# A change to a kernel

A Trainium2 kernel in raw Bass. Each change is traced through the code before it is run; then its result is given, and at the end why.

## The inputs

From the reference program:

~~~python
D_MODEL = 1024
BATCH = 1
SEQ = 256
DEPTH = 2
N_META = 16
D_RNN = D_MODEL
LRU_HEADS = 16
LRU_HEAD_DIM = D_RNN // LRU_HEADS
CONV_A = 4
LRU_C = 8.0
D_CONV = D_MODEL
CONV_B = 3
N_GROUPS = 4
EXPERTS_PER_GROUP = 8
N_EXPERTS = N_GROUPS * EXPERTS_PER_GROUP
TOP_K = 2
D_EXPERT = D_MODEL // 2
BLK = 128
N_MIXERS = 2
N_A_LAYERS = (DEPTH + 1) // 2
N_B_LAYERS = DEPTH // 2
ALPHA = (2.0 * DEPTH) ** 0.25
BETA = (8.0 * DEPTH) ** -0.25
LN_EPS = 1e-5
SSM_GROUP = 16
N_GROUPS_2 = D_MODEL // SSM_GROUP
SSM_STATE = 64
DT_MIN = 1e-3
DT_MAX = 1e-1
N_HEADS = 8
QK_NOPE = 128
QK_ROPE = 64
V_HEAD = 128
Q_LORA = 384
KV_LORA = 256
ROPE_THETA = 10000.0
Q_BLOCK = 128
SM_SCALE = (QK_NOPE + QK_ROPE) ** -0.5
NEG_INF = -1e30
D_FF = 4 * D_MODEL
N_A_LAYERS_2 = DEPTH // 2
N_B_LAYERS_2 = DEPTH - N_A_LAYERS_2
DN_ALPHA = (2 * DEPTH) ** 0.25
DN_BETA = (8 * DEPTH) ** -0.25
RMS_EPS = 1e-6
_drawn_inputs = setup_inputs
def setup_inputs(seed=0):
    out = dict(first_inputs(seed))
    for name, value in second_inputs(seed + 1).items():
        if name != "x":
            out[name + "_2"] = value
    return out
def setup_inputs(seed=0):
    import zlib
    import numpy as np
    out = dict(_drawn_inputs(seed))
    spreads = {}
    factors = {'lru_conv_b': 3.752,
     'lru_b_a': 8.0,
     'lru_b_i': 8.0,
     'moe_b_group': 8.0,
     'moe_b_expert': 7.02,
     'ssm_lam_re_2': 64.0,
     'ssm_lam_im_2': 45.768,
     'ssm_log_dt_2': 46.848,
     'ssm_b_re_2': 63.936,
     'ssm_b_im_2': 64.0,
     'ssm_c_re_2': 64.0,
     'ssm_c_im_2': 64.0,
     'kv_norm_g_2': 8.0,
     'q_norm_g_2': 8.0}
    for name, (base, spread) in spreads.items():
        noise = np.random.default_rng([zlib.crc32(name.encode()), seed]).standard_normal(out[name].shape)
        drawn = base * np.exp(spread * noise) if base else spread * noise
        out[name] = __import__('jax').numpy.asarray(drawn.astype(out[name].dtype))
    for name, factor in factors.items():
        out[name] = (out[name] * factor).astype(out[name].dtype)
    return out
~~~

## The kernel

This version passes the check below. Parts that the changes do not touch are left out, as marked.

~~~python
from contextlib import ExitStack
import math
import numpy as np
import concourse.bass as bass
from concourse import mybir
F32 = mybir.dt.float32
I32 = mybir.dt.int32
U32 = mybir.dt.uint32
ALU = mybir.AluOpType
ACT = mybir.ActivationFunctionType
AX = mybir.AxisListType
P = 128
D = 1024
DC = D // P
NMETA = 16
SEQ = 256
T = NMETA + SEQ
BLOCKS = [(0, NMETA), (NMETA, P), (NMETA + P, P)]
ALPHA = 4.0 ** 0.25
LN_EPS = 1e-5
RMS_EPS = 1e-6
NG, EPG = 4, 8
NE = NG * EPG
DE = D // 2
CAP = 32
ROUND_ROWS = NE * CAP
MAX_ROUNDS = -(-T // CAP)
SLOT = 4096
NSLOT = 6
# ... lines 30 to 43 left out
SG, SC, SS = 64, 16, 64
# ... lines 45 to 51 left out
BIG = 1.0e30
# ... lines 53 to 58 left out
def first_and_second_block(nc, a, out):
    tab_dram = nc.dram_tensor("s5_tables", [3, P, SLOT], F32).ap()
    ctx = ExitStack()
    with ctx:
# ... lines 63 to 69 left out
        def share(kind, counts):
            total = 0
            for name, n in counts:
                shared[name], base[name] = kind, total
                total += n
        for kind in ("var", "sd", "normed"):
            share(kind, [(f"{n}_{kind}", len(b)) for n, b in ln_blocks.items()])
        for kind in ("turned", "hT"):
            share(kind, [(f"x_{kind}", 6)] + [(f"{n}_{kind}", 2 * len(b)) for n, b in ln_blocks.items()])
        share("mixed", [(f"{n}_mixed", len(b)) for n, b in ln_blocks.items() if n.startswith("mix")])
        share("piece", [(f"{n}_piece", 7 if n.startswith("mlp") else 1) for n in ln_blocks if not n.startswith("ffn")])
        share("products", [(f"{n}_products", 7) for n in ("s5", "mlp0", "mla", "mlp1")])
        share("sums", [(f"{n}_sums", k) for n, k in (("s5", 2), ("mlp0", 8), ("mla", 2), ("mlp1", 8))])
        for kind in ("gate_up", "silu", "hidT_ready", "down", "y_ready", "weights_in_slots", "combined"):
            share(kind, [(f"{kind}{l}", NE) for l in range(2)])
        share("one_hots", [(f"one_hots{l}", NGRP + 1) for l in range(2)])
        share("rows_picked", [(f"rows_picked{l}", NE) for l in range(2)])
# ... lines 87 to 93 stand in the diff
        share("ff_weights", [("sc_weights", SC_UNITS - 1), ("glu_weights", GLU_UNITS)] + [(f"ff_weights{l}", 8) for l in range(2)])
        share("ff_tokens", [("sc_tokens", 1), ("glu_tokens", 1)] + [(f"ff_tokens{l}", 1) for l in range(2)])
        share("dve_constants", [("par_ready", 1), ("lam", 1), ("soft", 1), ("p_half", 1), ("p_theta", 1), ("s5_coef", 1),
                                ("s5_x", 4), ("s5_same", 1), ("s5_shift", 1), ("s5_d", 1), ("maps_ready", 1),
                                ("rot_turns", 1), ("sel_ready", 1), ("s5_u_dve", 2), ("angles", 1)])
        share("act_constants", [("lam_exp", 1), ("p_dt", 1), ("p_tanh", 1), ("p_sin", 4), ("rot_abs", 1), ("rot_ready", 3), ("s5_u_act", 2), ("glu_sig", 4), ("a_tab", 3),
# ... lines 100 to 111 left out
        def S(name):
            name = shared.get(name, name)
            if name not in sems:
                sems[name] = nc.alloc_semaphore(name)
            return sems[name]
        def nth(name, count):
            return S(name), base.get(name, 0) + count
# ... lines 119 to 122 left out
        tmp_a = sb("tmp_a", [P, D])
        rowb = sb("rowb", [P, D])
        multi = sb("multi", [P, 3072])
        ident = sb("ident", [P, P])
        ones = sb("ones", [P, P])
        before = sb("before", [P, P])
# ... lines 129 to 131 left out
        iota_e = sb("iota_e", [P, P])
# ... lines 133 to 135 left out
        first_rows = sb("first_rows", [P, 1])
# ... lines 137 to 141 left out
        choices = sb("choices", [P, 3, 4])
        slots_left = sb("slots_left", [P, 3, 2])
# ... lines 144 to 148 left out
        ps = ctx.enter_context(nc.psum_tensor("ps", [P, 8, 512], F32))
# ... lines 150 to 163 left out
        one_hot = rowb[:, 0:3 * P].rearrange("p (b s) -> p b s", b=3)
        meta_w = [rowb[:, 384 + 64 * b:448 + 64 * b].rearrange("p (q t) -> p q t", q=4) for b in range(2)]
        silu = [rowb[:, 512 + 128 * b:640 + 128 * b] for b in range(2)]
        hid = [rowb[:, 768 + 128 * b:896 + 128 * b] for b in range(2)]
        quad_sum, meta_quads = rowb[:, 0:NMETA], multi[:, 2048:3072]
        y_out = [multi[:, 2048 + 256 * b:2304 + 256 * b] for b in range(2)]
        hidT = [multi[:, 2560 + 128 * b:2688 + 128 * b] for b in range(2)]
# ... lines 171 to 178 left out
        lw, lo = a["lru_w_in"][0], a["lru_w_out"][0]
# ... lines 180 to 215 left out
        place, turn, at = {}, {}, 0
        turns = [0] * NSLOT
        holder = [None] * NSLOT
        free_when = {}
        expert_slots, expert_turn, expert_free, expert_order = {}, {}, {}, {}
        def place_experts(l):
# ... lines 222 to 228 left out
            for e in range(NE):
                for kind in ("gate", "up", "down"):
                    if e == EXTRA or (e, kind) == (EARLY, "down"):
                        expert_slots[l, e, kind] = None
                        continue
                    turned = e if e < EXTRA else e - 1
                    s = sets[turned % 2][kind]
                    expert_slots[l, e, kind] = s
                    expert_turn[l, e, kind], turns[s] = turns[s], turns[s] + 1
                    expert_free[l, e, kind] = holder[s]
                    holder[s] = (("down" if kind == "down" else "gate_up") + str(l), e + 1)
        for name, _, over in plan:
            if name.startswith("experts"):
                place_experts(int(name[-1]))
                at += NSLOT // 2
            else:
                s = at % NSLOT
                place[name], turn[name] = s, turns[s]
                free_when[name], holder[s] = holder[s], over
                turns[s] += 1
                at += 1
# ... lines 250 to 266 left out
        def pair_part(j, first, n=1):
            bank, at = next((pair_bank[j % 4][i], row.index(first)) for i, row in enumerate(((2, 6, 1, 3), (4, 5, 7))) if first in row)
# ... lines 269 to 272 left out
        def first_sums(p_):
            at = (2048, 5120)[p_] if p_ < 2 else 8192 + 4096 * (p_ % 2)
# ... lines 275 to 328 left out
        HC = TC // 2
# ... lines 330 to 351 left out
        def sc_part(u, first, n=1):
# ... lines 353 to 362 left out
        xT = [region(DC * CAP * b, DC, CAP) for b in range(2)]
# ... lines 364 to 464 left out
        def by_row(x):
            return x.rearrange("p (i r) -> p r i", r=4)
        def picked_by_row(c, n):
            return ps[:, 6, 0:2 * P].rearrange("p (i c) -> p c i", c=DC)[:, c:c + n, :]
# ... lines 469 to 564 left out
        def _(pool):
            step = [0]
            def link(ins):
                step[0] += 1
                ins.then_inc(S("pool_step"), 1)
                pool.wait_ge(*nth("pool_step", step[0]))
# ... lines 571 to 583 left out
            for l in range(2):
# ... lines 585 to 588 left out
                pool.dma_start(b_route[0:1, l, 0:NG], a["moe_b_group"][l:l + 1, :]).then_inc(S("route_loaded"), 16)
# ... lines 590 to 651 left out
            for g in range(DC + 1):
                if g < DC:
# ... lines 654 to 658 left out
                    nc.gpsimd.tensor_tensor(v[:, 1], p1[:, 1], p2[:, 0], ALU.subtract).then_inc(S("s5_v"), 1)
# ... lines 660 to 675 left out
        def _(pe):
# ... lines 677 to 690 left out
            def project(name, c, bank, t0, n, sem_):
# ... lines 692 to 736 left out
            def rows_by_products(n, ready, first=4, order=((1, 0), (2, 0), (1, 1), (2, 1), (6, 0), (5, 0), (6, 1), (5, 1))):
                for i, j in order + ((3, 0), (3, 1), (7, 0), (7, 1), (4, 0), (4, 1)):
                    if i == 1:
                        slot_wait(pe, f"{pieces_of[n]}{j}")
                        pe.wait_ge(*nth(ready, (first, 8)[j]))
# ... lines 742 to 749 left out
                        mm.then_inc(S(f"{n}_piece"), 1)
            def gate_up(x, bank, gu, chunks=range(DC)):
                for k in chunks:
                    for q in range(4):
                        mm = pe.matmul(ps[32 * q:32 * q + 32, bank, 0:256].rearrange("p (u n) -> p u n", u=2),
                                       x[:, k, :], gu[:, k, :, P * q:P * q + P], start=(k == 0), stop=(k == DC - 1))
                return mm
            def pair(g):
                return ring[:, g:g + 2, :].rearrange("p u (k n) -> p k u n", k=DC)
            def down(hT_, bank, halves):
                for k in range(4):
                    w = halves[k // 2].rearrange("p (k n) -> p k n", k=2)
                    for q in range(4):
                        mm = pe.matmul(ps[32 * q:32 * q + 32, bank, 0:256], hT_[:, 32 * k:32 * k + 32],
# ... lines 764 to 767 left out
            def dispatch(blocks, bank):
                for k in range(DC):
                    at = CAP * k
# ... lines 771 to 775 left out
            def pick_rows(l, blocks, e):
                for i, b in enumerate(blocks):
                    m = BLOCKS[b][1]
                    for q in range(4):
                        mm = pe.matmul(ps[32 * q:32 * q + 32, 6, 0:2 * P], one_hot[0:m, i, CAP * (e % GROUP):CAP * (e % GROUP) + CAP],
                                       hres[0:m, b, 2 * P * q:2 * P * q + 2 * P], start=(i == 0), stop=(i == len(blocks) - 1),
                                       skip_group_check=True)
                mm.then_inc(S(f"rows_picked{l}"), 1)
# ... lines 784 to 838 left out
            def keep_busy(n):
                for _ in range(n):
                    pe.matmul(ps[:, 5, 0:288], before[:, :], w_route[:, 1, :, :].rearrange("p k n -> p (k n)"), start=True, stop=True)
            def moe(l):
                blocks = moe_blocks[l]
                nb = len(blocks)
                def logits(i):
                    b = blocks[i]
                    t0, m = BLOCKS[b]
                    out_ = ps[0:m, 7, 36 * i:36 * i + 36]
                    for k in range(DC):
                        pe.matmul(out_, hT[:, k, t0:t0 + m], w_route[:, l, k, :], start=(k == 0 and b == 1), stop=False,
                                  skip_group_check=True)
                    return pe.matmul(out_, ones[0:1, 0:m], b_route[0:1, l, :], start=False, stop=(i == nb - 1),
                                     skip_group_check=True)
# ... lines 854 to 856 left out
                for i in range(nb):
                    transposes(f"mix{l}", blocks, f"mix{l}_normed", only=i)
                    if blocks[i] >= 1:
                        if blocks[i] == 1:
                            keep_busy(2 if l == 0 else 4)
                            pe.wait_ge(*nth(f"mix{l}_var", nb))
                        pe.wait_ge(*nth(f"mix{l}_hT", 2 * i + 2))
                        mm = logits(i)
                    if blocks[i] == 1:
                        if l == 0:
# ... lines 867 to 886 stand in the diff
                    for i, b in enumerate(blocks):
                        m = BLOCKS[b][1]
                        at = BLOCKS[b][0] - (0 if l == 0 else NMETA)
                        mm = pe.transpose(ps[0:4, 7, at:at + m], choices[0:m, i, :], ident[0:m, 0:m])
                    mm.then_inc(S(f"choices_turned{l}"), 1)
# ... lines 892 to 906 left out
                for e in range(NE):
                    b = e % 2
                    pe.wait_ge(*nth(f"xT_ready{l}", 1 if e == 0 else e + 2))
# ... lines 910 to 913 left out
                    if gate_ is None:
                        pe.wait_ge(*nth(f"extra_gu{l}", 32))
                        gu = extra_gu[l].rearrange("p (u k n) -> p k u n", u=2, k=DC)
                    else:
                        for kind in ("gate", "up"):
                            pe.wait_ge(loaded[expert_slots[l, e, kind]], (expert_turn[l, e, kind] + 1) * 16)
                        gu = pair(gate_)
                    if e >= 2:
                        pe.wait_ge(*nth(f"y_ready{l}", e - 1))
                    if e == 0:
# ... lines 924 to 932 stand in the diff
                        spread_choices()
                        rounds = pe.value_load(rounds_i[0:1, l:l + 1], min_val=1, max_val=MAX_ROUNDS)
                    if e >= 2:
                        weigh_in(e - 1)
                    if e in KEEP_AT:
                        keep_rows(KEEP_AT.index(e) + 1)
                    if 1 <= e and e + 1 < NE:
                        pe.wait_ge(*nth(f"one_hots{l}", (e + 1) // GROUP + 2))
# ... lines 941 to 944 left out
                        pe.wait_ge(*nth(f"xT_ready{l}", e + 2))
                        pick_rows(l, blocks, e + 1)
                    pe.wait_ge(*nth(f"hidT_ready{l}", e + 1))
# ... lines 948 to 950 left out
                    elif e == EXTRA:
                        pe.wait_ge(*nth("extra_down", 16 * (l + 1)))
                        last = halves_of(extra_down[l])
                    else:
# ... lines 955 to 960 stand in the diff
                    if l == 0 and e == META_AT:
                        pe.wait_ge(*nth("xT_ready0", META_AT + 3))
                        for c in range(DC):
                            mm = pe.transpose(ps[:, 6, NMETA * c:NMETA * c + NMETA], hres[0:NMETA, 0, P * c:P * c + P], ident[0:NMETA, 0:NMETA])
# ... lines 965 to 972 left out
                with pe.If(rounds > 1):
                    pe.wait_ge(*nth(f"y_ready{l}", NE))
                    with pe.Fori(1, rounds) as r:
                        with pe.Fori(0, NE) as e:
                            n = (r - 1) * NE + e
                            pe.wait_ge(*nth(f"more_slots{l}", n + 1))
                            dispatch(blocks, 6).then_inc(S(f"more_dispatched{l}"), 1)
                            pe.wait_ge(*nth(f"more_xT{l}", n + 1))
                            pe.wait_ge(*nth(f"more_loaded{l}", (n + 1) * 48))
                            gate_up(xT[0], 4, pair(0)).then_inc(S(f"more_gate_up{l}"), 1)
                            pe.wait_ge(*nth(f"more_hidT{l}", n + 1))
                            down(hidT[0], 4, halves_of(ring[:, 2, :])).then_inc(S(f"more_used{l}"), 1)
# ... lines 985 to 1052 left out
            pe.matmul(ps[:, 4, 0:NTAIL], ones[:, :], meta_acc[:, 0, :], start=True, stop=True).then_inc(S("meta_summed"), 1)
# ... lines 1054 to 1069 left out
            pe.matmul(ps[:, 5, 0:NTAIL], ones[:, :], meta_acc[:, 1, :], start=True, stop=True).then_inc(S("meta_squared"), 1)
# ... lines 1071 to 1375 left out
        def _(act):
            A = nc.scalar.activation
            step = [0]
            def link(ins):
                step[0] += 1
                ins.then_inc(S("act_step"), 1)
                act.wait_ge(*nth("act_step", step[0]))
            def evac_turned(n, blocks, bank=0, only=None):
                for i, b in enumerate(blocks):
# ... lines 1385 to 1387 left out
                    for h in range(2):
                        j = 2 * i + h
                        act.wait_ge(*nth(f"{n}_turned", j + 1))
                        if n == "ffn1":
                            A(hT[:, 4 * h:4 * h + 4, NMETA:T].rearrange("p m (k c) -> p m k c", k=CHUNK)[:, :, :, 32 * i:32 * i + 32],
                              ps[:, bank + j % 2, :].rearrange("p (m c k) -> p m k c", m=4, k=CHUNK), ACT.Copy).then_inc(S(f"{n}_hT"), 1)
# ... lines 1394 to 1449 left out
            def moe(l):
                blocks = moe_blocks[l]
# ... lines 1452 to 1462 left out
                evac_turned(f"mix{l}", blocks, only=nb - 1)
                act.wait_ge(*nth(f"glog{l}", 1))
                rt = tmp_a[:, :]
                A(rt[:, 16:16 + 4 * nb], rt[:, 0:4 * nb], ACT.Exp).then_inc(S(f"gexp{l}"), 1)
                act.wait_ge(*nth(f"vdiff{l}", 1))
                A(rt[:, 36:36 + nb], rt[:, 32:32 + nb], ACT.Exp).then_inc(S(f"vexp{l}"), 1)
                for e in range(NE):
                    b = e % 2
                    act.wait_ge(*nth(f"gate_up{l}", e + 1))
                    A(silu[b], ps[:, 4 + b, 0:P], ACT.Silu).then_inc(S(f"silu{l}"), 1)
                    if e == 0:
                        act.wait_ge(*nth(f"choices_turned{l}", 1))
                        A(flat[:, 0:nt], ps[0:4, 7, 0:nt], ACT.Copy).then_inc(S(f"choices_flat{l}"), 1)
                    if e == 1:
                        act.wait_ge(*nth(f"choices_spread{l}", 1))
                        A(spread[:, :, 0:nt], ps[:, 0:4, 0:nt], ACT.Copy).then_inc(S(f"spread_out{l}"), 1)
# ... lines 1479 to 1486 left out
                with act.If(rounds > 1):
                    with act.Fori(1, rounds) as r:
                        with act.Fori(0, NE) as e:
# ... lines 1490 to 1494 left out
                            A(silu[0], ps[:, 4, 0:P], ACT.Silu).then_inc(S(f"more_silu{l}"), 1)
# ... lines 1496 to 1579 left out
            for b in range(2):
                for i, (bank, n, full, dst) in enumerate(((2, KVL, KVL + ROPE, ckv), (4, QL, QL, cq))):
                    act.wait_ge(*nth("latent", 2 * b + i + 1))
                    A(dst[:, b, :], ps[:, bank + b, 0:full], ACT.Copy).then_inc(S("latent_out"), 1)
# ... lines 1584 to 1634 left out
        def _(dve):
            V = nc.vector
            step = [0]
            def link(ins):
                step[0] += 1
                ins.then_inc(S("dve_step"), 1)
                dve.wait_ge(*nth("dve_step", step[0]))
# ... lines 1642 to 1705 left out
            def mix_norm(n):
                blocks = ln_blocks[n]
# ... lines 1708 to 1715 left out
            def one_hots(l, slots):
                nb = len(moe_blocks[l])
                for i in range(nb):
                    ins = V.tensor_scalar(one_hot[:, i, slots], iota_e[:, slots], slots_left[:, i, 0:1], None, ALU.is_equal)
                link(ins)
                for i in range(nb):
                    ins = V.scalar_tensor_tensor(out=one_hot[:, i, slots], in0=iota_e[:, slots], scalar=slots_left[:, i, 1:2],
                                                 in1=one_hot[:, i, slots], op0=ALU.is_equal, op1=ALU.add)
                ins.then_inc(S(f"one_hots{l}"), 1)
            def next_one_hots(l, g):
                nb = len(moe_blocks[l])
                dve.wait_ge(*nth(f"rows_picked{l}", GROUP * g))
                link(V.tensor_scalar(slots_left[:, 0:nb, :], slots_left[:, 0:nb, :], float(-P), None, ALU.add))
                one_hots(l, slice(0, P))
            def slot_weights(l, e):
                nt = T if l == 0 else SEQ
                w, u, at = weights_t[e % 2][:, 0:nt], weights_u[:, 0:nt], slot_ids[:, e:e + 1]
# ... lines 1733 to 1736 left out
                V.scalar_tensor_tensor(out=w, in0=spread[:, 0, 0:nt], scalar=at, in1=spread[:, 2, 0:nt], op0=ALU.is_equal, op1=ALU.mult)
                link(V.scalar_tensor_tensor(out=u, in0=spread[:, 1, 0:nt], scalar=at, in1=spread[:, 3, 0:nt],
                                            op0=ALU.is_equal, op1=ALU.mult))
                ins = V.tensor_tensor(w, w, u, ALU.add)
                if l == 0:
                    link(ins)
# ... lines 1743 to 1751 stand in the diff
                    return t[:, at:at + 2 * nb * w].rearrange("p (k b w) -> p k b w", k=2, b=nb)
# ... lines 1753 to 1766 stand in the diff
                def down_from(w):
                    return from_end[:, NE - w:NE].unsqueeze(1).to_broadcast([P, nb, w])
                for r in range(4):
# ... lines 1770 to 1781 stand in the diff
                    V.scalar_tensor_tensor(out=em[:, j].rearrange("p (g e) -> p g e", g=NG),
                                           in0=pen[:, j].unsqueeze(2).to_broadcast([P, NG, EPG]), scalar=-BIG,
# ... lines 1784 to 1804 stand in the diff
                link(V.tensor_tensor(cmp8, wide(rk, MAX_ROUNDS - 1, 2 * nb),
                                     marks[:, :].unsqueeze(1).to_broadcast([P, 2 * nb, MAX_ROUNDS - 1]), ALU.is_ge))
                link(V.tensor_reduce(p2, cmp8, AX.X, ALU.add))
# ... lines 1808 to 1837 stand in the diff
                return pre[0:SG, i, :]
            def prep_coef():
                dve.wait_ge(*nth("p_dt", 1))
                link(V.tensor_scalar(pr(3), lr, dt, None, ALU.mult))
# ... lines 1842 to 1909 left out
            def prep_input(k):
                if k == 0:
                    dve.wait_ge(*nth("prep_out", 5))
                def wide(t):
                    return t.unsqueeze(2).to_broadcast([P, SG, SC])
# ... lines 1915 to 1926 left out
                def wide(t):
                    return t.unsqueeze(2).to_broadcast([P, ST, SC])
# ... lines 1929 to 1939 left out
            def s5_constants(e):
# ... lines 1941 to 1944 left out
                for n in TURNS_AT.get(e, ()):
# ... lines 1946 to 1955 left out
                    elif n in (10, 11):
                        dve.wait_ge(*nth("prep_turned", n + 1))
                        for h in range(2):
                            r = slice(64 * h, 64 * h + 64)
                            ins = V.tensor_copy(tab_t[r, 16 * (n - 10):16 * (n - 10) + 16, 3 * SC:4 * SC],
                                                ps[r, 6, :].rearrange("p (t e c) -> p t e c", t=16, e=2)[:, :, h, :])
                        ins.then_inc(S("prep_out"), 1)
# ... lines 1963 to 1971 left out
                if e == 16:
# ... lines 1973 to 1975 left out
                    V.tensor_copy(spread_ch.rearrange("p (e k c) -> p e k c", e=2, k=4),
                                  same_ch.rearrange("p (e c) -> p e c", e=2).unsqueeze(2).to_broadcast([P, 2, 4, SC])).then_inc(S("s5_same"), 1)
                if e == 17:
                    link(V.memset(shifted, 0.0))
                    for k in range(1, 4):
                        ins = V.tensor_copy(shifted[:, k - 1, :].rearrange("p (e n) -> p e n", e=2)[:, :, 0:64 - SC * k],
                                            ident[:, :].rearrange("p (e n) -> p e n", e=2)[:, :, SC * k:64])
                    ins.then_inc(S("s5_shift"), 1)
# ... lines 1984 to 1988 left out
            def rotations(e):
                iota_w = iota_c.unsqueeze(1).to_broadcast([P, ST, NCH])
                def wide(i):
                    return phase[:, i, :].unsqueeze(2).to_broadcast([P, ST, NCH])
# ... lines 1993 to 2009 left out
                if e == 13:
# ... lines 2011 to 2016 left out
                    for k in range(CHUNK):
                        ins = V.tensor_copy(eight[:, k, :, k, :], fold_ch.rearrange("p (e c) -> p e c", e=2))
                    ins.then_inc(S("sel_ready"), 1)
            def moe(l):
                blocks = moe_blocks[l]
                mix_norm(f"mix{l}")
                route(l)
                for e in range(NE):
                    b = e % 2
                    if e >= 2:
# ... lines 2027 to 2038 stand in the diff
                            slot_weights(l, first)
                    dve.wait_ge(*nth(f"down{l}", e + 1))
                    V.tensor_copy(y_out[b], ps[:, 4 + b, 0:256]).then_inc(S(f"y_ready{l}"), 1)
# ... lines 2042 to 2048 left out
                with dve.If(rounds > 1):
                    nb, nt = len(blocks), T if l == 0 else SEQ
                    w, u, at = weights_t[0][:, 0:nt], weights_u[:, 0:nt], slot_ids[:, NE:NE + 1]
                    dve.wait_ge(*nth(f"combined{l}", NE))
                    V.tensor_scalar(slots_left[:, 0:nb, :], slots_left[:, 0:nb, :], float(-P), None, ALU.add)
                    V.tensor_scalar(at, slot_ids[:, 0:1], float(ROUND_ROWS), None, ALU.add).then_inc(S(f"more_at{l}"), 1)
                    with dve.Fori(1, rounds) as r:
                        with dve.Fori(0, NE) as e:
                            n = (r - 1) * NE + e
                            dve.wait_ge(*nth(f"more_at{l}", n + 1))
                            for i in range(nb):
                                ins = V.tensor_scalar(one_hot[:, i, 0:CAP], iota_e[:, 0:CAP], slots_left[:, i, 0:1], None, ALU.is_equal)
                            ins.then_inc(S(f"more_firsts{l}"), 1)
                            dve.wait_ge(*nth(f"more_firsts{l}", n + 1))
                            for i in range(nb):
                                ins = V.scalar_tensor_tensor(out=one_hot[:, i, 0:CAP], in0=iota_e[:, 0:CAP], scalar=slots_left[:, i, 1:2],
                                                             in1=one_hot[:, i, 0:CAP], op0=ALU.is_equal, op1=ALU.add)
                            ins.then_inc(S(f"more_slots{l}"), 1)
                            V.scalar_tensor_tensor(out=w, in0=spread[:, 0, 0:nt], scalar=at, in1=spread[:, 2, 0:nt],
                                                   op0=ALU.is_equal, op1=ALU.mult)
                            V.scalar_tensor_tensor(out=u, in0=spread[:, 1, 0:nt], scalar=at, in1=spread[:, 3, 0:nt],
                                                   op0=ALU.is_equal, op1=ALU.mult).then_inc(S(f"more_halves{l}"), 1)
# ... lines 2071 to 2077 left out
                            V.tensor_tensor(hid[0], silu[0], ps[:, 4, P:2 * P], ALU.mult).then_inc(S(f"more_hid{l}"), 1)
                            dve.wait_ge(*nth(f"more_hid{l}", n + 1))
                            V.transpose(hidT[0].rearrange("p (r s) -> p r s", r=4), by_row(hid[0])).then_inc(S(f"more_hidT{l}"), 1)
# ... lines 2081 to 2083 left out
                            V.tensor_scalar(at, at, float(CAP), None, ALU.add).then_inc(S(f"more_at{l}"), 1)
# ... lines 2085 to 2087 left out
                if l == 0:
                    V_x = meta_x.rearrange("p (q h) t -> p h q t", h=2)
                    tail = slice(NMETA - NTAIL, NMETA)
                    for h in range(2):
                        ins = V.scalar_tensor_tensor(out=V_x[:, h], in0=meta_h[:, :, :].rearrange("p (q h) t -> p h q t", h=2)[:, h, :, tail],
# ... lines 2093 to 2095 left out
                    V.tensor_reduce(meta_acc[:, 0, :], meta_x.rearrange("p c t -> p t c"), AX.X, ALU.add).then_inc(S("meta_sum"), 1)
                for i, b in enumerate((1, 2)):
# ... lines 2098 to 2107 left out
                    if l == 0 and i == 0:
# ... lines 2109 to 2113 left out
                        V.tensor_reduce(meta_acc[:, 1, :], meta_x.rearrange("p c t -> p t c"), AX.X, ALU.add).then_inc(S("meta_square"), 1)
# ... lines 2115 to 2134 left out
            ins.then_inc(S("ident"), 1)
# ... lines 2136 to 2183 left out
            for m in range(DC):
# ... lines 2185 to 2191 left out
                ins.then_inc(S("lru_conv"), 1)
# ... lines 2193 to 2197 left out
            V.tensor_scalar(quad_sum, iota_e[:, 0:NMETA], slot_ids[:, NE:NE + 1], None, ALU.is_equal).then_inc(S("quad_sum"), 1)
# ... lines 2199 to 2220 left out
            def sc_joined(u):
# ... lines 2222 to 2228 left out
                V.tensor_tensor(both[:, :, HC:TC], one(sc_u[:, 1]), two_(sc_part(u, 4, 2)), ALU.add).then_inc(S("sc_joined"), 1)
# ... lines 2230 to 2516 left out
~~~

## The check

Each version is built for the chip and then run in the instruction-level simulator with its race detector on. The run must end, and the outputs must be finite and agree with the reference within bounds. A version can fail by a data race, a semaphore race, a deadlock, NaN or inf, wrong values, a read of memory that it has not written, or a refusal by the build. The simulator fills memory that was never written with NaN and refuses most reads of bytes that still belong to an earlier tile. The race detector takes semaphore waits and drains, with what follows from them, as order. Queue order serves between TensorE's matmuls and transposes, except in the row-tile case below; on another engine it does not order a compute instruction's write after an earlier compute instruction's read, whatever the distance. It also counts as data races, when nothing orders them, two engines on one PSUM bank and 32-partition quadrant, reads included; two matmuls from different row tiles of one tiling mode into one bank and quadrant; and two Pool instructions in which different Q7 cores both read or both write the same 16 partitions, the cores being counted from each operand's start partition. A wait on an engine's compute instruction covers its earlier compute instructions. Most reads of SBUF or PSUM bytes last written under another tensor's name are refused, padding included.

## Change 1, to the kernel above

~~~diff
--- before.py
+++ after.py
@@ -87,7 +87,7 @@
         share("xT_ready", [(f"xT_ready{l}", NE + 1) for l in range(2)])
         for kind in ("logits", "choice", "ranks", "totals", "glog", "gexp", "vdiff", "vexp", "choices_ready",
                      "choices_turned", "choices_flat", "choices_spread", "spread_out", "rounds_known"):
-            share(kind, [(f"{kind}{l}", 1) for l in range(2)])
+            share(kind, [(f"{kind}{l}", 2 if kind in ("choice", "ranks") else 1) for l in range(2)])
         share("masked", [(f"masked{l}", 3 - l) for l in range(2)])
         for kind in ("ff_pair", "ff_copied", "ff_sq"):
             share(kind, [(f"{kind}{l}", NPAIR) for l in range(2)])
@@ -867,20 +867,24 @@
                             logits(0)
                         keep_busy(0 if l == 0 else 1)
                 mm.then_inc(S(f"logits{l}"), 1)
-                keep_busy(8 if l == 0 else 7)
+                def running_ranks(out_, o, w):
+                    for d_ in range(nb):
+                        mm = pe.matmul(out_[:, w * d_:w * nb], (before if d_ == 0 else ones)[:, :], o[:, 0:w * (nb - d_)],
+                                       start=(d_ == 0), stop=(d_ == nb - 1), skip_group_check=True)
+                    mm.then_inc(S(f"ranks{l}"), 1)
+                keep_busy(1)
                 pe.wait_ge(*nth(f"choice{l}", 1))
-                o = rowb[:, 800:800 + 32 * nb]
-                for d_ in range(nb):
-                    mm = pe.matmul(ps[:, 6, 32 * d_:32 * nb], (before if d_ == 0 else ones)[:, :], o[:, 0:32 * (nb - d_)],
-                                   start=(d_ == 0), stop=(d_ == nb - 1), skip_group_check=True)
-                mm.then_inc(S(f"ranks{l}"), 1)
-                for j in range(nb):
-                    mm = pe.matmul(ps[:, 7, P:P + 32], ones[:, :], o[:, 32 * j:32 * j + 32], start=(j == 0), stop=(j == nb - 1),
-                                   skip_group_check=True)
-                mm.then_inc(S(f"totals{l}"), 1)
-                keep_busy(4)
+                running_ranks(ps[:, 4, 384:384 + nb], tmp_a[:, 64:64 + nb], 1)
                 pe.wait_ge(*nth(f"one_hots{l}", 1))
                 pick_rows(l, blocks, 0)
+                def all_ranks():
+                    pe.wait_ge(*nth(f"choice{l}", 2))
+                    o = tmp_a[:, 640:640 + 32 * nb]
+                    running_ranks(ps[:, 6, 0:32 * nb], o, 32)
+                    for j in range(nb):
+                        mm = pe.matmul(ps[:, 7, P:P + 32], ones[:, :], o[:, 32 * j:32 * j + 32], start=(j == 0), stop=(j == nb - 1),
+                                       skip_group_check=True)
+                    mm.then_inc(S(f"totals{l}"), 1)
                 def turn_choices():
                     pe.wait_ge(*nth(f"choices_ready{l}", 1))
                     pe.wait_ge(*nth(f"rounds_known{l}", 1))
@@ -924,9 +928,7 @@
                         gate_up(xT[0], 4, gu, range(0, DC // 2))
                         pe.wait_ge(*nth(f"xT_ready{l}", 2))
                         gate_up(xT[0], 4, gu, range(DC // 2, DC)).then_inc(S(f"gate_up{l}"), 1)
-                        pe.wait_ge(*nth(f"one_hots{l}", 2))
-                        pick_rows(l, blocks, 1)
-                        turn_choices()
+                        all_ranks()
                     else:
                         gate_up(xT[b], 4 + b, gu).then_inc(S(f"gate_up{l}"), 1)
                     if e == 1:
@@ -955,6 +957,10 @@
                         pe.wait_ge(loaded[down_], (expert_turn[l, e, "down"] + 1) * 16)
                         last = halves_of(ring[:, down_, :])
                     down(hidT[b], 4 + b, last).then_inc(S(f"down{l}"), 1)
+                    if e == 0:
+                        pe.wait_ge(*nth(f"one_hots{l}", 2))
+                        pick_rows(l, blocks, 1)
+                        turn_choices()
                     if e == 1:
                         pe.wait_ge(*nth(f"spread_out{l}", 1))
                         weigh_in(0)
@@ -1743,9 +1749,17 @@
                     ins = V.tensor_tensor(meta_w[e % 2], w[:, 0:NMETA].unsqueeze(1).to_broadcast([P, 4, NMETA]),
                                           quarter[:, 0:4].unsqueeze(2).to_broadcast([P, 4, NMETA]), ALU.mult)
                 ins.then_inc(S(f"weights_in_slots{l}"), 1)
+            def inner_rows(l, e):
+                b = e % 2
+                dve.wait_ge(*nth(f"silu{l}", e + 1))
+                link(V.tensor_tensor(hid[b], silu[b], ps[:, 4 + b, P:2 * P], ALU.mult))
+                V.transpose(hidT[b].rearrange("p (r s) -> p r s", r=4), by_row(hid[b])).then_inc(S(f"hidT_ready{l}"), 1)
+            def turn_rows(l, e):
+                dve.wait_ge(*nth(f"rows_picked{l}", e + 1))
+                V.transpose(xT[e % 2], picked_by_row(0, DC)).then_inc(S(f"xT_ready{l}"), 1)
             def route(l):
                 nb = len(moe_blocks[l])
-                rt, rb = tmp_a[:, :], rowb[:, :]
+                rt = tmp_a[:, :]
                 def v3(t, at, w):
                     return t[:, at:at + nb * w].rearrange("p (b w) -> p b w", b=nb)
                 def both_of(t, at, w):
@@ -1753,14 +1767,15 @@
                 glog, gm = v3(rt, 0, NG), rt[:, 12:12 + nb]
                 gexp, vdiff, vexp = v3(rt, 16, NG), rt[:, 32:32 + nb], rt[:, 36:36 + nb]
                 gsum, gidx, pen = rt[:, 40:40 + nb], rt[:, 44:44 + nb], v3(rt, 48, NG)
-                v1, v2, p1 = (rt[:, 64 + 4 * j:64 + 4 * j + nb] for j in range(3))
+                p1, largest = rt[:, 72:72 + nb], v3(rt, 176, 8)
+                first, far, leads = (rt[:, at:at + nb] for at in (64, 68, 84))
                 cmax, nround, fl = rt[:, 96:97], rt[:, 97:98], rt[:, 100:108]
                 ix, rk, p2 = (rt[:, at:at + 2 * nb] for at in (112, 120, 128))
                 from_end = rt[:, 136:168]
-                em, ind = v3(rb, 0, NE), v3(rb, 96, NE)
-                o12 = both_of(rb, 192, NE)
-                both = v3(rb, 800, NE)
-                picked, cmp8 = both_of(rb, 384, NE), rb[:, 576:576 + 16 * nb].rearrange("p (b w) -> p b w", w=MAX_ROUNDS - 1)
+                em, at_least, own = v3(rt, 352, NE), both_of(rt, 736, NE), v3(rt, 256, NE)
+                o12 = both_of(rt, 448, NE)
+                both = v3(rt, 640, NE)
+                picked, cmp8 = both_of(rt, 736, NE), rt[:, 928:928 + 16 * nb].rearrange("p (b w) -> p b w", w=MAX_ROUNDS - 1)
                 lo = ps[:, 7, 0:36 * nb].rearrange("p (b n) -> p b n", b=nb)
                 def wide(x, w, n=nb):
                     return x.unsqueeze(2).to_broadcast([P, n, w])
@@ -1770,12 +1785,33 @@
                     V.tensor_copy(picks[:, r, :], ident[0:4, r:r + 1].to_broadcast([4, P]))
                 dve.wait_ge(*nth(f"mix{l}_normed", nb))
                 link(V.tensor_scalar(from_end, iota_e[:, 0:NE], -1.0, float(NE), ALU.mult, ALU.add))
+                ins = V.tensor_copy(own, down_from(NE))
+                if nb == 3:
+                    link(ins)
+                    link(V.tensor_scalar(own[:, 0], own[:, 0], 1.0, None, ALU.add))
+                    link(V.tensor_scalar(own[:, 0], own[:, 0], first_rows[:, 0:1], None, ALU.mult))
+                    V.tensor_scalar(own[:, 0], own[:, 0], -1.0, None, ALU.add)
                 dve.wait_ge(*nth(f"logits{l}", 1))
+                for j in range(nb):
+                    V.max(out=largest[:, j], in_=lo[:, j, NG:NG + EPG])
                 link(V.tensor_reduce(gm, lo[:, :, 0:NG], AX.X, ALU.max))
+                V.tensor_tensor(leads, lo[:, :, 0], gm, ALU.is_ge)
+                link(V.tensor_tensor(first, lo[:, :, NG], largest[:, :, 1], ALU.is_ge))
+                if nb == 3:
+                    V.scalar_tensor_tensor(out=first[:, 0:1], in0=leads[:, 0:1], scalar=first_rows[:, 0:1], in1=first[:, 0:1],
+                                           op0=ALU.mult, op1=ALU.mult)
+                rest = slice(nb - 2, nb)
+                V.tensor_tensor(first[:, rest], first[:, rest], leads[:, rest], ALU.mult).then_inc(S(f"choice{l}"), 1)
+                dve.wait_ge(*nth(f"choice{l}", 1))
+                link(V.tensor_scalar(far, first, -float(P), float(P), ALU.mult, ALU.add))
                 V.tensor_tensor(glog, lo[:, :, 0:NG], wide(gm, NG), ALU.subtract).then_inc(S(f"glog{l}"), 1)
                 dve.wait_ge(*nth(f"glog{l}", 1))
-                link(V.tensor_scalar(pen, glog, 0.0, None, ALU.is_ge))
-                link(V.tensor_tensor(pen, pen, down_from(NG), ALU.mult))
+                link(V.scalar_tensor_tensor(out=pen, in0=glog, scalar=0.0, in1=down_from(NG), op0=ALU.is_ge, op1=ALU.mult))
+                dve.wait_ge(*nth(f"ranks{l}", 1))
+                for i in range(nb):
+                    ins = V.scalar_tensor_tensor(out=one_hot[:, i, 0:CAP], in0=ps[:, 4, 384 + i:385 + i].to_broadcast([P, CAP]),
+                                                 scalar=far[:, i:i + 1], in1=iota_e[:, 0:CAP], op0=ALU.add, op1=ALU.is_equal)
+                ins.then_inc(S(f"one_hots{l}"), 1)
                 link(V.tensor_reduce(gidx, pen, AX.X, ALU.max))
                 link(V.tensor_tensor(pen, down_from(NG), wide(gidx, NG), ALU.not_equal))
                 for j in range(nb):
@@ -1784,21 +1820,40 @@
                                            in1=lo[:, j, NG:NG + NE].rearrange("p (g e) -> p g e", g=NG),
                                            op0=ALU.mult, op1=ALU.add).then_inc(S(f"masked{l}"), 1)
                 dve.wait_ge(*nth(f"masked{l}", nb))
-                for k, v in enumerate((v1, v2)):
-                    o, x = o12[:, k], ix[:, nb * k:nb * k + nb]
-                    link(V.tensor_reduce(v, em, AX.X, ALU.max))
-                    link(V.tensor_tensor(ind, em, wide(v, NE), ALU.is_ge))
-                    link(V.tensor_tensor(ind, ind, down_from(NE), ALU.mult))
-                    link(V.tensor_reduce(x, ind, AX.X, ALU.max))
-                    link(V.tensor_tensor(o, down_from(NE), wide(x, NE), ALU.is_equal))
-                    if k == 0:
-                        link(V.scalar_tensor_tensor(out=em, in0=o, scalar=-3.0 * BIG, in1=em, op0=ALU.mult, op1=ALU.add))
-                if nb == 3:
-                    link(V.tensor_scalar(o12[:, :, 0], o12[:, :, 0], first_rows[:, 0:1], None, ALU.mult))
+                x1, x2 = ix[:, 0:nb], ix[:, nb:2 * nb]
+                for j in range(nb):
+                    ins = V.max(out=largest[:, j], in_=em[:, j])
+                link(ins)
+                for k in range(2):
+                    for j in range(nb):
+                        ins = V.scalar_tensor_tensor(out=at_least[:, k, j], in0=em[:, j], scalar=largest[:, j, k:k + 1],
+                                                     in1=from_end, op0=ALU.is_ge, op1=ALU.mult)
+                link(ins)
+                dve.wait_ge(*nth(f"rows_picked{l}", 1))
+                for c in (0, DC // 2):
+                    V.transpose(xT[0][:, c:c + DC // 2, :], picked_by_row(c, DC // 2)).then_inc(S(f"xT_ready{l}"), 1)
+                link(V.tensor_reduce(x1, at_least[:, 0], AX.X, ALU.max))
+                for j in range(nb):
+                    ins = V.scalar_tensor_tensor(out=at_least[:, 1, j], in0=from_end, scalar=ix[:, j:j + 1],
+                                                 in1=at_least[:, 1, j], op0=ALU.not_equal, op1=ALU.mult)
+                V.tensor_tensor(o12[:, 0], own, wide(x1, NE), ALU.is_equal)
+                V.tensor_tensor(vdiff, largest[:, :, 1], largest[:, :, 0], ALU.subtract).then_inc(S(f"vdiff{l}"), 1)
+                dve.wait_ge(*nth(f"vdiff{l}", 1))
+                link(V.tensor_reduce(x2, at_least[:, 1], AX.X, ALU.max))
+                link(V.tensor_tensor(o12[:, 1], own, wide(x2, NE), ALU.is_equal))
                 V.tensor_tensor(both, o12[:, 0], o12[:, 1], ALU.add).then_inc(S(f"choice{l}"), 1)
-                V.tensor_tensor(vdiff, v2, v1, ALU.subtract).then_inc(S(f"vdiff{l}"), 1)
                 link(V.tensor_scalar(ix, ix, -float(CAP), float(ROUND_ROWS), ALU.mult, ALU.add))
-                dve.wait_ge(*nth(f"ranks{l}", 1))
+                dve.wait_ge(*nth(f"gexp{l}", 1))
+                link(V.tensor_reduce(gsum, gexp, AX.X, ALU.add))
+                link(V.reciprocal(gsum, gsum))
+                dve.wait_ge(*nth(f"vexp{l}", 1))
+                link(V.tensor_scalar(p1, vexp, 1.0, None, ALU.add))
+                link(V.reciprocal(p1, p1))
+                link(V.tensor_tensor(p1, p1, gsum, ALU.mult))
+                V.tensor_copy(choices[:, 0:nb, 2], p1)
+                V.tensor_tensor(choices[:, 0:nb, 3], p1, vexp, ALU.mult)
+                inner_rows(l, 0)
+                dve.wait_ge(*nth(f"ranks{l}", 2))
                 rank = ps[:, 6, 0:32 * nb].rearrange("p (b e) -> p b e", b=nb).unsqueeze(1).to_broadcast([P, 2, nb, NE])
                 link(V.tensor_tensor(picked, o12, rank, ALU.mult))
                 link(V.tensor_reduce(rk, picked.rearrange("p k b e -> p (k b) e"), AX.X, ALU.add))
@@ -1808,30 +1863,15 @@
                 link(V.scalar_tensor_tensor(out=rk, in0=p2, scalar=float(ROUND_ROWS - CAP), in1=rk, op0=ALU.mult, op1=ALU.add))
                 link(V.tensor_tensor(slots_left[:, 0:nb, :].rearrange("p b k -> p k b"), rk.rearrange("p (k b) -> p k b", k=2),
                                      ix.rearrange("p (k b) -> p k b", k=2), ALU.add))
-                link(V.tensor_tensor(picked, iota_e[:, 0:CAP].unsqueeze(1).unsqueeze(1).to_broadcast([P, 2, nb, CAP]),
-                                     slots_left[:, 0:nb, :].rearrange("p b k -> p k b").unsqueeze(3).to_broadcast([P, 2, nb, CAP]),
-                                     ALU.is_equal))
-                V.tensor_tensor(one_hot[:, 0:nb, 0:CAP], picked[:, 0], picked[:, 1], ALU.add).then_inc(S(f"one_hots{l}"), 1)
                 one_hots(l, slice(CAP, P))
-                V.tensor_copy(choices[:, 0:nb, 0:2], slots_left[:, 0:nb, :])
-                dve.wait_ge(*nth(f"gexp{l}", 1))
-                link(V.tensor_reduce(gsum, gexp, AX.X, ALU.add))
-                link(V.reciprocal(gsum, gsum))
-                dve.wait_ge(*nth(f"rows_picked{l}", 1))
-                for c in (0, DC // 2):
-                    V.transpose(xT[0][:, c:c + DC // 2, :], picked_by_row(c, DC // 2)).then_inc(S(f"xT_ready{l}"), 1)
-                dve.wait_ge(*nth(f"vexp{l}", 1))
-                link(V.tensor_scalar(p1, vexp, 1.0, None, ALU.add))
-                link(V.reciprocal(p1, p1))
-                link(V.tensor_tensor(p1, p1, gsum, ALU.mult))
-                V.tensor_copy(choices[:, 0:nb, 2], p1)
-                V.tensor_tensor(choices[:, 0:nb, 3], p1, vexp, ALU.mult).then_inc(S(f"choices_ready{l}"), 1)
+                V.tensor_copy(choices[:, 0:nb, 0:2], slots_left[:, 0:nb, :]).then_inc(S(f"choices_ready{l}"), 1)
                 dve.wait_ge(*nth(f"totals{l}", 1))
                 link(V.tensor_reduce(cmax, ps[:, 7, P:P + 32], AX.X, ALU.max))
                 link(V.tensor_scalar(fl, marks[:, :], cmax, None, ALU.is_lt))
                 link(V.tensor_reduce(nround, fl, AX.X, ALU.add))
                 link(V.tensor_scalar(nround, nround, 1.0, None, ALU.add))
                 V.tensor_copy(rounds_i[0:1, l:l + 1], nround[0:1, :]).then_inc(S(f"rounds_known{l}"), 1)
+                turn_rows(l, 1)
             lr, li = pre[0:SG, 0, :], pre[0:SG, 1, :]
             dt = pre[0:SG, 2, 1:2]
             def pr(i):
@@ -2027,12 +2067,10 @@
                         slot_weights(l, e)
                     if e % GROUP == GROUP - 1 and e + 1 < NE:
                         next_one_hots(l, (e + 1) // GROUP)
-                    dve.wait_ge(*nth(f"silu{l}", e + 1))
-                    link(V.tensor_tensor(hid[b], silu[b], ps[:, 4 + b, P:2 * P], ALU.mult))
-                    V.transpose(hidT[b].rearrange("p (r s) -> p r s", r=4), by_row(hid[b])).then_inc(S(f"hidT_ready{l}"), 1)
-                    if e + 1 < NE:
-                        dve.wait_ge(*nth(f"rows_picked{l}", e + 2))
-                        V.transpose(xT[(e + 1) % 2], picked_by_row(0, DC)).then_inc(S(f"xT_ready{l}"), 1)
+                    if e > 0:
+                        inner_rows(l, e)
+                        if e + 1 < NE:
+                            turn_rows(l, e + 1)
                     if e == 1:
                         dve.wait_ge(*nth(f"spread_out{l}", 1))
                         for first in range(2):
~~~

### Trace

1. Hunks in order.
- Semaphores: "choice" and "ranks" get two counts per layer.
- PE routing: `running_ranks` first writes bank 4, columns 384:384+nb, from `tmp_a[:, 64:64+nb]`. `all_ranks` later writes bank 6 and the totals in bank 7 from `tmp_a[:, 640:]`.
- PE expert 0: `all_ranks()` follows gate_up. `pick_rows(…,1)` and `turn_choices()` move behind `down` of expert 0.
- DVE: `inner_rows` and `turn_rows` are factored out.
- `route`: scratch moves from rowb to tmp_a, `V.max` gives the top values, and expert 0's one-hot is made early.
- DVE loop: expert 0's inner rows and expert 1's turn now sit in `route`.

2. Semaphore totals. Layer l has base 2l for choice. DVE increments after `first` and after `both`, and PE waits for 1 and 2. For ranks, PE increments in each `running_ranks`, and DVE waits for 1 and 2. one_hots gets one from the early loop and one from `one_hots(l, slice(CAP, P))`, still the same first two counts. xT_ready gets 2 from the halves, then 3 from `turn_rows(l, 1)`, and 33 = NE + 1 after `turn_rows(l, 31)`. The loop's `if e > 0` leaves out exactly what `route` did. The counts agree.

3. Scratch overlap, nb = 3. In tmp_a: glog 0:12, gm 12:15, gexp 16:28, vdiff 32:35, vexp 36:39, gsum 40:43, gidx 44:47, pen 48:60, first 64:67, far 68:71, p1 72:75, leads 84:87, cmax and nround 96:98, fl 100:108, ix 112:118, rk 120:126, p2 128:134, from_end 136:168, largest 176:200, own 256:352, em 352:448, o12 448:640, both 640:736, at_least and picked 736:928, cmp8 928:976. All lie under 1024, and only at_least and picked share. `picked` is written after the linked reduce into x2, the last reader of at_least. Does the move out of rowb matter? one_hot is rowb 0:384 and silu[0] is 512:640, both now filled while routing continues; old em and cmp8 would have overlapped them, and the new places do not. Other tenants of tmp_a 168:1024 at that time are in lines left out.

4. Is the early choice the right one? `largest[:, :, 1]` is the second value of the eight group-0 logits, and `leads` says group 0 reaches the maximum. On a tie the full path takes the lowest index, as `down_from` with max does, so expert 0 wins ties as is_ge grants it. em equals the raw logit in the leading group, since the penalty there is 0 × -BIG. `far` is 0 for a chosen row and 128 otherwise; the final slot for expert 0 is 32·0 + rank, and `rank + far == iota` over 0..31 gives the same one-hot. Rank 40 matches nothing in either form. Values agree.

5. Block 0 in layer 0 has 16 real rows. `first[:, 0:1]` is multiplied by leads and by first_rows, so others become 0. `own[:, 0]` becomes (d+1)·f-1, which is d for real rows and -1 otherwise; x1 and x2 are never negative, so no match arises. For nb = 2, `rest` is 0:2 and covers both blocks; for nb = 3 it is 1:3. Both masks close.

6. The second expert: `at_least` holds from_end where em reaches the k-th value. The first max gives x1; `not_equal` removes x1 from k = 1; the next max is x2. With a tied top pair, largest[0] = largest[1] and the two lowest indices come out, as before.

7. `running_ranks` with w = 1, nb = 3: d=0 writes columns 0:3 with `before`, d=1 columns 1:3 from o 0:2 with ones, and d=2 column 2:3 from o 0:1. Only d=0 starts, so later ones accumulate. `start` clears bank 4's bits; no group is open there. The gate_up of expert 0 starts anew in bank 4, columns 0:256, after DVE's read of column 384, because PE waits one_hots 1 before `pick_rows`, which precedes it.

8. PSUM conflicts. The first `pick_rows` writes bank 6 while DVE reads logits in bank 7. DVE turns bank 6 into xT[0] and PE is in bank 4. `all_ranks` comes after `xT_ready` 2, so bank 6 is free of DVE; it waits choice 2, after the masked reads of bank 7, so the totals are free too. DVE reads rank in bank 6 while PE may run `down` in bank 4; `inner_rows(l, 0)` has already read bank 4, and PE waited for hidT_ready 1. `pick_rows` 1 overwrites bank 6 only after one_hots 2, behind the linked rank product. `turn_choices` waits rounds_known, behind cmax's read of bank 7. The Trainium skill's bank-and-quadrant rule is met.

9. Is there a cycle? DVE waits gexp and vexp; ACT gets glog and vdiff earlier. ACT's Silu needs gate_up 1, which needs xT_ready 2, incremented before vdiff. DVE `inner_rows` then waits Silu; PE is in `all_ranks` needing only choice 2, already incremented. DVE waits ranks 2, slots follow, one_hots 2 follows; PE after hidT_ready 1 does `down`, then `pick_rows` 1, then waits choices_ready and rounds_known; both precede DVE's `turn_rows` wait for rows_picked 2. ACT waits choices_turned after Silu 0; nothing ahead of it needs ACT again. PE at expert 1 finds xT_ready 3. In the loop's pass for expert 31, the last, `turn_rows` is skipped. No cycle.

10. DVE order, where the Trainium skill says back-to-back ops need a semaphore for a read after write. The `V.max` writes are covered by the link on gm; leads by the link on first; first by the wait on choice 1; glog by its own wait; own by the later links. The `not_equal` writes into at_least are covered by the wait on vdiff, as is x1's use before ix is rewritten. `both` and o12 are covered by the link on ix. The choices columns 2:4 are covered by the increment of choices_ready. The second `V.max` overwrites largest after its linked reader. Each closes.

11. Operands. `V.max` takes 8 and 32 elements, from PSUM and SBUF, giving 8. `leads`, `first` and the one-hot op each have one PSUM tensor input and the other in SBUF. The broadcast of a `[P, 1]` PSUM column to CAP is a step of 0, like the ident broadcast. All operands start at partition 0.

12. WAR across engines: `first` and `both` in tmp_a are read by PE. Neither is rewritten before DVE waits ranks 1 and totals 1. hid[0] at rowb 768:896 no longer meets `both`, since that moved to tmp_a.

13. Nothing found leads to a failure. The riskiest new access is bank 6 being reused for pick, rank and pick again, closed by `pe.wait_ge(*nth(f"one_hots{l}", 2))` and xT_ready 2. What remains open is the unseen use of tmp_a above column 168. The forecast is a pass.

Verdict before the run: it passes the check (chance of passing: 81 in 100).

### Result

The version passed the check. It also gave the right result on a Trainium2 chip.

## Why change 1 passed

A near version failed with a data race:

~~~text
RaceCondition: Single-core race (core 0)
WRITE(rowb) without proper synchronization with prior op READ(rowb) which is PE instruction #303, but this WRITE is only synchronized with PE instructions through #299.
Prior Instruction I-1262 :  PE Matmult out=[dt.float32@ps_set+396288:[[4096, 32], [1, 256]]] in=[dt.float32@hres_set+768:[[3072, 16], [1, 256]], dt.float32@rowb_set:[[1024, 16], [1, 32]]] start_tensor_calc=True stop_tensor_calc=False tile_size=(32, 32) tile_position=(0, 96) 
[cut]
~~~

From that version to this one (the hunks that bear on the fault; 4 others are left out):

~~~diff
--- before.py
+++ after.py
@@ -887,5 +880,5 @@
                 def all_ranks():
                     pe.wait_ge(*nth(f"choice{l}", 2))
-                    o = rowb[:, 800:800 + 32 * nb]
+                    o = tmp_a[:, 640:640 + 32 * nb]
                     running_ranks(ps[:, 6, 0:32 * nb], o, 32)
                     for j in range(nb):
@@ -1767,5 +1760,5 @@
             def route(l):
                 nb = len(moe_blocks[l])
-                rt, rb = tmp_a[:, :], rowb[:, :]
+                rt = tmp_a[:, :]
                 def v3(t, at, w):
                     return t[:, at:at + nb * w].rearrange("p (b w) -> p b w", b=nb)
@@ -1780,8 +1773,8 @@
                 ix, rk, p2 = (rt[:, at:at + 2 * nb] for at in (112, 120, 128))
                 from_end = rt[:, 136:168]
-                em, at_least, own = v3(rb, 0, NE), both_of(rb, 384, NE), v3(rt, 256, NE)
-                o12 = both_of(rb, 192, NE)
-                both = v3(rb, 800, NE)
-                picked, cmp8 = both_of(rb, 384, NE), rb[:, 576:576 + 16 * nb].rearrange("p (b w) -> p b w", w=MAX_ROUNDS - 1)
+                em, at_least, own = v3(rt, 352, NE), both_of(rt, 736, NE), v3(rt, 256, NE)
+                o12 = both_of(rt, 448, NE)
+                both = v3(rt, 640, NE)
+                picked, cmp8 = both_of(rt, 736, NE), rt[:, 928:928 + 16 * nb].rearrange("p (b w) -> p b w", w=MAX_ROUNDS - 1)
                 lo = ps[:, 7, 0:36 * nb].rearrange("p (b n) -> p b n", b=nb)
                 def wide(x, w, n=nb):
~~~

The change makes expert 0's one-hot early, so PE's `pick_rows(l, blocks, 0)` reads rowb 0:32 of each block while DVE is still routing. Routing scratch that shares these columns must therefore wait for that read, or move elsewhere. Here `em` is `v3(rt, 352, NE)`, in tmp_a 352:448, with `own`, `o12`, `both`, `at_least` and `cmp8` in tmp_a 256:976, while `one_hot` keeps rowb 0:384.

The near version kept `em` at `v3(rb, 0, NE)`, columns 0:96. Its message names PE #303: tile position (0, 96), 16 rows, rowb at offset 0, which is the q = 3 matmul of block 0 in layer 0's first pick, into bank 6. DVE was ordered with PE only through #299, likely the last matmul counted by `ranks0`. The message does not name the write; likely it is the first masked write into `em`, which comes before DVE's `rows_picked` wait. That is an unordered write after read, by the message's rule.

In the kernel before the change the same rowb scratch was safe, because `one_hot[:, 0:nb, 0:CAP]` was filled after the last use of `em`. The later `one_hots(l, slice(CAP, P))` writes 32:128, disjoint from the pick.

The trace in hindsight. The forecast was right. Step 3 decided it: "old em and cmp8 would have overlapped them, and the new places do not", which is the near version's fault as far as `em` goes. Step 12 adds the same point for `both` at 800:896 against hid[0] at 768:896. Step 13 named bank 6's reuse as the riskiest access; the near run broke instead on rowb 0:32, the columns its message names. Step 3's other tenants of tmp_a, and step 13's open use above column 168, rested on left-out lines; the pass settles them for the simulator, and the correct chip run agrees.

To carry over. When a change lets another engine read a buffer earlier, list every scratch view that shares its columns and check that each write to them after the buffer is filled waits for that read, or has moved elsewhere.
